# A change to a kernel

A Trainium2 kernel in raw Bass. Each change is traced through the code before it is run; then its result is given, and at the end why.

## The inputs

From the reference program:

~~~python
D_MODEL = 1024
BATCH = 1
SEQ = 512
DEPTH = 2
DEC_BATCH = 8
DEC_SEQ = 4
PAST_LEN = 256
PAGE_SIZE = 128
N_A = DEPTH // 2
N_B = DEPTH - N_A
RWKV_HEAD_DIM = 64
RWKV_HEADS = D_MODEL // RWKV_HEAD_DIM
DECAY_LORA = 64
AAA_LORA = 64
MV_LORA = 32
GATE_LORA = 160
NSA_HEADS = 16
NSA_KV_HEADS = 4
NSA_HEAD_DIM = D_MODEL // NSA_HEADS
NSA_GROUP = NSA_HEADS // NSA_KV_HEADS
CMP_STRIDE = 16
CMP_LEN = 32
CMP_R = CMP_LEN // CMP_STRIDE
CMP_HIDDEN = 256
SEL_BLOCK = 64
SEL_TOP = 16
WINDOW = 512
Q_BLOCK = 64
N_GROUPS = 4
GROUP_EXPERTS = 4
N_EXPERTS = N_GROUPS * GROUP_EXPERTS
EXPERT_TOP = 2
EXPERT_FF = 512
NORM_EPS = 1e-6
LNX_EPS = 64e-5
NEG = -1e30
kernel_name = 'yoco_rwkv7_nsa_hmoe_step'
~~~

## The kernel

This version passes the check below. Parts that the changes do not touch are left out, as marked.

~~~python
import concourse.bass as bass
from concourse import mybir
from contextlib import ExitStack
F32 = mybir.dt.float32
I32 = mybir.dt.int32
ALU = mybir.AluOpType
ACT = mybir.ActivationFunctionType
AX = mybir.AxisListType
D = 1024
KT = D // 128
SEQ = 512
DB, DS = 8, 4
NS = DB * DS
T = SEQ + NS
HALF = T // 2
NC = 1 + DB
PAIRS = 8
CH = 64
NCH = SEQ // CH
NQ = NCH // 2
G, HD, NH, HG = 4, 64, 16, 4
# ... lines 22 to 31 left out
def allocate(nc, ctx, io):
    B = Bufs()
    def sb(stack, name, shape, dt=F32):
        return stack.enter_context(nc.sbuf_tensor(name, shape, dt))
    B.ident = sb(ctx, "ident", [128, 128])
    B.ones = sb(ctx, "ones", [128, 128])
    B.upper = sb(ctx, "upper", [128, 128])
    B.zeros = sb(ctx, "zeros", [128, 256])
    B.idx = sb(ctx, "idx", [128, 16])
    B.pairs = [sb(ctx, f"pairs{l}", [128, 1], I32) for l in range(2)]
    B.eps_rms = sb(ctx, "eps_rms", [128, 1])
    B.eps_lnx = sb(ctx, "eps_lnx", [128, 1])
    B.xT = sb(ctx, "xT", [128, KT, T])
    B.fT = sb(ctx, "fT", [128, KT, T])
    B.vT = sb(ctx, "vT", [128, 5, 128])
    B.modT = sb(ctx, "modT", [128, 112, NC])
    B.coef = sb(ctx, "coef", [128, KT, NC])
    B.rstd = sb(ctx, "rstd", [128, T])
    B.tmp_s = sb(ctx, "tmp_s", [128, 2, NS])
    rw = ExitStack()
    B.blk_ones = sb(rw, "blk_ones", [128, 128])
    B.up2 = sb(rw, "up2", [128, 2, CH])
    B.low = sb(rw, "low", [128, CH])
    B.up16 = sb(rw, "up16", [128, CH])
    B.low16 = sb(rw, "low16", [128, CH])
    B.offu = {m: sb(rw, f"offu{m}", [128, CH]) for m in (16, 32)}
    B.id64 = sb(rw, "id64", [128, CH])
    B.s_up2 = sb(rw, "s_up2", [128, 2, NS])
    B.row_sel = sb(rw, "row_sel", [128, DB])
    B.row_v = sb(rw, "row_v", [128, 1])
    B.half_cols = sb(rw, "half_cols", [128, 4, KT])
    B.seg_start = sb(rw, "seg_start", [128, T])
    B.head_in = sb(rw, "head_in", [128, PAIRS, 16])
    B.mixed = sb(rw, "mixed", [128, D])
    B.mixed2 = sb(rw, "mixed2", [128, T])
    B.head_out, B.g2b = B.mixed[0:16].rearrange("k (p m) -> k p m", p=PAIRS), B.mixed[32:64]
    B.kinv, B.hg2 = B.mixed2[0:16], B.mixed2[32:64]
    B.fac = sb(rw, "fac", [128, PAIRS, NCH])
    B.facs = sb(rw, "facs", [128, PAIRS, DB])
    B.rkv = [sb(rw, f"rkv{i}", [128, KT, T]) for i in range(3)]
    B.hwa = sb(rw, "hwa", [128, T])
    B.hw, B.ha = B.hwa[0:64], B.hwa[64:128]
    B.hg = sb(rw, "hg", [128, T])
    B.wa2 = sb(rw, "wa2", [128, D])
    B.w2, B.a2 = B.wa2[0:64], B.wa2[64:128]
    B.g2 = sb(rw, "g2", [128, D])
    st = ExitStack()
    B.xt = sb(st, "xt", [128, 5, D])
    B.vs = sb(st, "vs", [128, 5, 128])
    B.low128 = sb(st, "low128", [128, 128])
    B.up128 = sb(st, "up128", [128, 2, 128])
    B.bm = {m: sb(st, f"bm{m}", [128, 128]) for m in (4, 16, 32)}
    B.cact = sb(st, "cact", [128, NC, KT])
    B.adaw = [sb(st, f"adaw{i}", [128, KT, 512]) for i in range(3)]
    B.adas = [sb(st, f"adas{i}", [NC, 512]) for i in range(2)]
    st.close()
    st = ExitStack()
    B.xx = sb(st, "xx", [128, KT, T])
    B.xm = [sb(st, f"xm{i}", [128, KT, T]) for i in range(2)]
    B.wp = [sb(st, f"wp{i}", [128, KT, 128]) for i in range(WP)]
    B.w1 = sb(st, "w1", [128, KT, 64])
    B.a1 = sb(st, "a1", [128, KT, 64])
    B.g1 = sb(st, "g1", [128, KT, 160])
    B.lasth = sb(st, "lasth", [128, NC, KT])
    B.lasto = sb(st, "lasto", [NC * KT, 128])
    st.close()
    st = ExitStack()
    B.p = {n: B.fT[:, i] for i, n in enumerate(("sg", "cum", "ta", "km", "kk", "e1", "e2", "en"))}
    B.AR = [sb(st, f"AR{i}", [128, 2, T]) for i in range(2)]
    B.BK = sb(st, "BK", [128, 2, T])
    B.tokV = [sb(st, f"tokV{i}", [128, NQ, 128]) for i in range(2)]
    B.tokk = [sb(st, f"tokk{i}", [128, NQ, 128]) for i in range(2)]
    B.tokb = [sb(st, f"tokb{i}", [128, NQ, 128]) for i in range(2)]
    B.AV = [sb(st, f"AV{i}", [128, NQ, 2, 2, HD]) for i in range(2)]
    B.U = sb(st, "U", [128, 2, NQ, CH])
# ... lines 107 to 115 stand in the diff
    B.RP = sb(st, "RP", [128, 2, NQ, CH])
    B.Y0 = sb(st, "Y0", [128, NQ, 2, HD])
    B.STh = sb(st, "STh", [128, NCH + 1, HD])
    B.yt = [sb(st, f"yt{i}", [128, 9, HD]) for i in range(2)]
    B.STs = [sb(st, f"STs{i}", [128, DB, HD]) for i in range(2)]
    B.stio = sb(st, "stio", [128, DB * 128])
    B.stin = B.stio[64:128].rearrange("i (b h j) -> i b h j", b=DB, h=2)
    B.stouts = B.stio[0:64].rearrange("i (b m) -> i b m", b=DB)
    B.stoutp = sb(st, "stoutp", [HD, 128])
    B.GT = sb(st, "GT", [128, 2, 64])
    B.XAR = sb(st, "XAR", [128, 2, 64])
    B.BKs = sb(st, "BKs", [128, HD])
    B.UV = sb(st, "UV", [128, HD])
    B.UVm = B.WU[:, 0:2].rearrange("p q h k j -> p (q h k) j")
    B.ysm = [sb(st, f"ysm{i}", [128, HD]) for i in range(2)]
    B.nmean = sb(st, "nmean", [128, 9])
    B.ssq = sb(st, "ssq", [128, 9])
    B.rstdy = sb(st, "rstdy", [128, 9])
# ... lines 134 to 137 left out
    B.ps = ctx.enter_context(nc.psum_tensor("bank", [128, 8, 512], F32))
    B.bank = [B.ps[:, i, :] for i in range(8)]
# ... lines 140 to 144 left out
    B.sem = sem
# ... lines 146 to 153 left out
def mod(B, layer, which):
    at = layer * 48 + which * KT
    return B.modT[:, at:at + KT, :]
def program(nc, io, out):
    ctx = ExitStack()
    with ctx:
        B = allocate(nc, ctx, io)
        S = B.sem
        block = ctx.enter_context(nc.Block())
        ident, bank = B.ident, B.bank
        @block.gpsimd
        def _(pool):
# ... lines 166 to 192 left out
            for h in range(2):
                keep(B.head_in[hs(h)], [[-2, PAIRS], [1, 16]], -h, 0, ALU.not_equal, 1.0)
# ... lines 195 to 197 left out
            link(pool.memset(B.seg_start[:, 0:SEQ:CH], 0.0))
# ... lines 199 to 359 left out
        def _(act):
# ... lines 361 to 369 left out
            for n in range(56):
# ... lines 371 to 382 left out
                if 32 <= n < 48 and h:
# ... lines 384 to 386 left out
                    act.activation((B.hwa, B.hg)[m % 2][:], B.rkv[1][:, m, :], ACT.Square, scale=vec(B, "k_k")[:, m:m + 1]).then_inc(S("ksq_ready"), 1)
# ... lines 388 to 391 left out
        def _(dve):
# ... lines 393 to 408 left out
            for h in range(2):
                r, c = at(h), at(h)
                dve.tensor_copy(B.up2[r], B.up128[r, :, c])
# ... lines 412 to 417 left out
            for Q in range(4):
                r = slice(32 * Q, 32 * Q + 32)
                dve.tensor_tensor(B.s_up2[r], B.up128[r, :, r], B.bm[4][r, r].unsqueeze(1).to_broadcast([32, 2, 32]), ALU.mult)
# ... lines 421 to 425 left out
            for m in (16, 32):
                dve.tensor_tensor(B.offu[m][:], B.offu[m][:], B.up2[:, 0, :], ALU.mult)
            dve.drain()
            for j in range(28):
                dve.wait_ge(S("ada_tr"), j + 1)
                bias = B.vT[:, 4, 4 * j:4 * j + 4].unsqueeze(2).to_broadcast([128, 4, NC])
# ... lines 432 to 440 left out
            hs = h[:, :, SEQ:T].rearrange("p k (b s) -> p k b s", s=DS)
            xs = B.xx[:, :, SEQ:T].rearrange("p k (b s) -> p k b s", s=DS)
            dve.tensor_tensor(xs[:, :, :, 1:DS], hs[:, :, :, 0:DS - 1], hs[:, :, :, 1:DS], ALU.subtract)
            dve.tensor_tensor(xs[:, :, :, 0], B.vT[:, 1, 0:64].rearrange("p (b k) -> p k b", k=KT), hs[:, :, :, 0], ALU.subtract)
            dve.tensor_copy(B.lasth[:, 0, :], h[:, :, SEQ - 1])
            dve.tensor_copy(B.lasth[:, 1:NC, :].rearrange("p n k -> p k n"), hs[:, :, :, DS - 1]).then_inc(S("lasth_ready"), 1)
# ... lines 447 to 460 left out
            dve.reciprocal(B.kinv, B.kinv).then_inc(S("kinv_ready"), 1)
# ... lines 462 to 464 left out
def act_norm(act, B, n):
    S = B.sem
    act.wait_ge(S("x_ready"), n) if n else act.wait_ge(S("in_ev"), 11)
    for k in range(KT):
        act.activation(B.fT[:, k], B.xT[:, k], ACT.Square).then_inc(S("norm_sq"), 1)
    act.wait_ge(S("norm_mm"), n + 1)
    for h in range(2):
        ins = act.activation(B.rstd[:, half(h)], B.bank[h][:, 0:HALF], ACT.Sqrt, bias=B.eps_rms[:, 0:1], scale=1.0 / D)
    ins.then_inc(S("norm_rt"), 1)
def act_scale(act, B, i, shift):
    S = B.sem
    for k in range(KT):
        act.wait_ge(S("norm_x"), KT * i + k + 1)
        x = B.fT[:, k, 0:SEQ]
        ins = act.activation(x, x, ACT.Identity, bias=shift[:, k, 0:1], scale=B.coef[:, k, 0:1])
    ins.then_inc(S("norm_rt"), 1)
def pe_norm_sum(pe, B, n):
    S = B.sem
# ... lines 483 to 487 left out
def dve_norm(dve, B, n, i, gain, shift, scale):
    S = B.sem
    g = vec(B, gain)
    if scale is not None:
        dve.scalar_tensor_tensor(out=B.coef[:], in0=scale, scalar=1.0, in1=g.unsqueeze(2).to_broadcast([128, KT, NC]),
                                 op0=ALU.add, op1=ALU.mult)
    if n is not None:
        dve.wait_ge(S("norm_rt"), ROOT_AT[n])
        dve.reciprocal(B.rstd[:], B.rstd[:])
    dve.drain()
    if scale is None:
# ... lines 499 to 501 left out
        return
    for k in range(KT):
        dve.tensor_tensor(B.fT[:, k], B.xT[:, k], B.rstd[:], ALU.mult).then_inc(S("norm_x"), 1)
    dve.drain()
    fs = B.fT[:, :, SEQ:T].rearrange("p k (b s) -> p k b s", s=DS)
    dve.tensor_tensor(fs, fs, B.coef[:, :, 1:NC].unsqueeze(3).to_broadcast([128, KT, DB, DS]), ALU.mult)
    dve.drain()
    dve.tensor_tensor(fs, fs, shift[:, :, 1:NC].unsqueeze(3).to_broadcast([128, KT, DB, DS]), ALU.add)
    dve.wait_ge(S("norm_rt"), SCALED_AT[i])
    dve.drain()
# ... lines 512 to 517 stand in the diff
    return slice(i * w, (i + 1) * w)
def chunk(q, r):
    return slice((2 * q + r) * CH, (2 * q + r + 1) * CH)
def pe_rwkv(pe, B):
# ... lines 522 to 535 stand in the diff
    for it in range(-1, PAIRS + 2):
# ... lines 537 to 551 stand in the diff
def dve_rwkv(dve, B):
    S = B.sem
    dve.wait_ge(S("rkv_ev"), 56)
    dve.memset(B.STh[:, 0], 0.0)
    dve.memset(B.XAR[:], 0.0)
    dve.memset(B.GT[:], 0.0)
    dve.drain()
    for Q in (1, 3):
        r = slice(32 * Q, 32 * Q + 32)
        dve.tensor_copy(B.GT[r, :, 32:64], B.ident[r, r].unsqueeze(1).to_broadcast([32, 2, 32]))
    for it in range(-1, PAIRS + 2):
        a, b, c, d = it + 1, it, it - 1, it - 2
        for s in range(8):
            dve.drain()
            if 0 <= b < PAIRS:
                dve_inverse(dve, B, b, s)
            if 0 <= c < PAIRS:
# ... lines 569 to 579 stand in the diff
    prep = a < PAIRS
    cs = slice(a * 128, (a + 1) * 128)
    if prep and s == 0:
        if a == 0:
            pe.wait_ge(S("lora2_loaded"), 64)
            pe.wait_ge(S("kinv_ready"), 1)
        if a >= 1:
            pe.wait_ge(S("st_in"), a)
        if a >= 2:
            pe.wait_ge(S("st_out_s_ev"), a - 1)
        if a >= 3:
# ... lines 591 to 594 left out
    if prep and s == 1:
# ... lines 596 to 599 left out
    if prep and s == 2:
# ... lines 601 to 605 left out
    if prep and s == 4:
        pe.wait_ge(S("tok_ev"), 2 * a + 1)
        pe.wait_ge(S("prep_dve"), 6 * a + 6)
        for i in range(2):
            for q in range(NQ):
                mm = pe.transpose(bank[5 + i][:, at(q, 128)], B.BK[:, i, at(q, 128)], ident[:])
        mm.then_inc(S("tok_mm"), 1)
    if prep and s == 5:
        pe.wait_ge(S("gram_ev"), 3 * a + 1)
        for q, h, r in UNITS4:
            mm = pe.matmul(bank[5 + h][hs(r), at(q, 128)], B.BK[hs(h), 0, chunk(q, r)], B.AR[a % 2][hs(h), :, chunk(q, r)], start=True, stop=True)
# ... lines 617 to 629 stand in the diff
            mm = pe.matmul(bank[5 + h][:, 0:HALF], B.g2b[:, cd], B.hg2[:, half(h)], start=False, stop=True)
        mm.then_inc(S("tail_mm"), 1)
def pe_second(pe, B, a, b, c, d, s):
    S, bank, ident = B.sem, B.bank, B.ident
    prep = a < PAIRS
    cs = slice(a * 128, (a + 1) * 128)
    if prep and s == 0:
        pe.wait_ge(S("prep_act"), 4 * a + 1)
        for h in range(2):
            mm = pe.matmul(bank[5 + h][:, 0:HALF], B.a2[:, cs], B.ha[:, half(h)], start=True, stop=True)
        mm.then_inc(S("prep_mm"), 1)
    if prep and s == 3:
        pe.wait_ge(S("prep_dve"), 6 * a + 4)
        pe.wait_ge(S("prep_dve"), 6 * a + 5)
        for i, src in enumerate([B.rkv[2][:, a], B.AR[a % 2][:, 0]]):
            for q in range(NQ):
                mm = pe.transpose(bank[5 + i][:, at(q, 128)], src[:, at(q, 128)], ident[:])
        mm.then_inc(S("tok_mm"), 1)
    if prep and s == 4:
        pe.wait_ge(S("tok_ev"), 2 * a + 2)
        for q, h, r in UNITS4:
            mm = pe.matmul(bank[5 + h][hs(r), at(q, 128)], B.BK[hs(h), 1, chunk(q, r)], B.AR[a % 2][hs(h), :, chunk(q, r)], start=True, stop=True)
            if q == NQ - 1:
                mm.then_inc(S("gram_mm"), 1)
    if 0 <= d < PAIRS and s == 5:
        if prep:
            pe.wait_ge(S("gram_ev"), 3 * a + 2)
# ... lines 657 to 663 stand in the diff
        for h in range(2):
            pe.matmul(bank[6][hs(h), 0:NS], B.yt[d % 2][hs(h), 8, :], ident[hs(h), 64 * h:64 * h + NS], start=True, stop=True).then_inc(S("tail_mm"), 1)
    if prep and s == 6:
        pe.wait_ge(S("gram_ev"), 3 * a + 3)
        pe.wait_ge(S("state_loaded"), 32 * (a + 1))
        for i in range(DB):
            mm = pe.transpose(bank[5][:, at(i)], B.stin[:, i].rearrange("i h j -> i (h j)"), ident[64:128, 64:128])
        mm.then_inc(S("st_in_mm"), 1)
    if s == 7:
        if 0 <= d < PAIRS:
            pe.wait_ge(S("pair_done"), d + 1)
        elif prep:
            pe.wait_ge(S("st_in"), a + 1)
# ... lines 677 to 679 left out
        if 0 <= b < PAIRS:
            pe.wait_ge(S("samp_ev"), 8 * (b + 1))
            for i in range(DB):
                mm = pe.transpose(bank[6 + i // 4][0:HD, at(i % 4, 128)], B.STs[b % 2][:, i], ident[:])
            mm.then_inc(S("st_out_s_mm"), 1)
def pe_inverse(pe, B, b, s):
    S, bank = B.sem, B.bank
    U, L, Lp, Tt, X, Ti = B.U, B.L, B.Lp, B.Tt[b % 2], B.X, B.Ti
    if s == 0:
        pe.wait_ge(S("gram_ev"), 3 * (b + 1))
# ... lines 690 to 693 left out
        if s in (1, 2, 3):
            pe.wait_ge(S("inv_act"), 5 * b + s)
        if s in (5, 7):
            pe.wait_ge(S("inv_act"), 5 * b + (s + 3) // 2)
        if s >= 2:
            pe.wait_ge(S("inv_dve"), 7 * b + s - 1)
    for q, h, r in UNITS4:
        p, i = hs(r), at(h * NQ + q)
        if s <= 2:
            if s < 2:
# ... lines 704 to 710 stand in the diff
            pe.matmul(bank[0][p, i], Tt[p, h, q], B.ident[p, p], start=True, stop=True)
            mm = pe.matmul(bank[1][p, i], L[p, h, q], Tt[p, h, q], start=True, stop=True)
        if s in (5, 7):
            mm = pe.matmul(bank[2][p, i], Ti[p, h, q], X[p, h, q], start=True, stop=True)
        if q == NQ - 1 and h == 1:
            mm.then_inc(S("inv_mm"), 1)
def act_inverse(act, B, b, s):
    S, bank = B.sem, B.bank
    flat = lambda t: t.rearrange("p h q t -> p (h q t)")
    if s in (0, 1, 2, 4, 6):
        act.wait_ge(S("inv_mm"), 16 * b + 2 * s + 2)
        if s < 2:
            act.activation(flat(B.U[:]), bank[0], ACT.Copy)
        if s == 0:
            act.activation(B.AV[b % 2][:, :, :, 1, :], bank[1].rearrange("p (h q i) -> p q h i", h=2, q=NQ), ACT.Copy)
        act.activation(flat(B.Lp[:] if s <= 2 else B.Ti), bank[2 if s <= 2 else 0], ACT.Copy).then_inc(S("inv_act"), 1)
def dve_inverse(dve, B, b, s):
    S, bank = B.sem, B.bank
# ... lines 729 to 734 left out
    if s in (4, 6):
        m = B.offu[16 if s == 4 else 32]
        dve.tensor_tensor(B.X.rearrange("p h q t -> p (h q) t"), bank[1].rearrange("p (n t) -> p n t", t=CH),
                          m[:].unsqueeze(1).to_broadcast([128, 8, CH]), ALU.mult).then_inc(S("inv_dve"), 1)
    if s in (5, 7):
        dve.tensor_tensor(Tt[:], quad(2), Tt[:], ALU.add).then_inc(S("inv_dve"), 1)
def pe_post(pe, B, c, s):
    S, bank = B.sem, B.bank
    x = c % 2
    if s == 0:
        pe.wait_ge(S("inv_dve"), 7 * (c + 1))
        pe.wait_ge(S("inv_act"), 5 * c + 1)
        if c >= 1:
            pe.wait_ge(S("post_dve"), 3 * c)
        for q, h, r in UNITS4:
            n = 2 * q + h
            mm = pe.matmul(bank[3 + n // 4][hs(r), at(n % 4, 128)], B.Tt[x][hs(r), h, q], B.AV[x][hs(r), q, h].rearrange("s k j -> s (k j)"),
                           start=True, stop=True)
            if n == 7:
# ... lines 754 to 766 stand in the diff
            mm = pe.matmul(bank[3 + r][hs(h), at(q)], B.WU[hs(r), q, h, 0], B.Rb[x][hs(r), h, q], start=True, stop=True)
            if q == NQ - 1:
                mm.then_inc(S("post_mm"), 1)
    if s == 3:
        pe.wait_ge(S("post_dve"), 3 * c + 2)
# ... lines 772 to 778 stand in the diff
    if 4 <= s <= 6:
        pe_chunk(pe, B, c, 2 * s - 5)
    if s == 7:
        pe.wait_ge(S("chunk_ev"), 7 * (c + 1))
        pe.wait_ge(S("post_act"), 2 * c + 2)
        for q, h, r in UNITS4:
            mm = pe.matmul(bank[3 + h][hs(r), at(q)], B.RP[hs(h), r, q], B.STh[hs(h), 2 * q + r], start=True, stop=True)
            if q == NQ - 1:
                mm.then_inc(S("post_mm"), 1)
def pe_chunk(pe, B, c, k):
    S = B.sem
    if k >= 2:
        pe.wait_ge(S("chunk_ev"), 7 * c + k - 1)
    for h in range(2):
        pe.matmul(B.bank[3][hs(h), 0:HD], B.At[hs(h), k % 2, k // 2], B.STh[hs(h), k], start=True, stop=True).then_inc(S("chunk_mm"), 1)
def dve_chunk(dve, B, c, k):
    S = B.sem
# ... lines 796 to 799 left out
def act_post(act, B, c, s):
    S = B.sem
    if s == 0:
        act.wait_ge(S("post_mm"), 16 * c + 2)
        act.activation(B.WU[:].rearrange("p q h k j -> p (q h k j)"), B.ps[:, 3:5, :].rearrange("p b n -> p (b n)"), ACT.Copy).then_inc(S("post_act"), 1)
    if s == 3:
        act.wait_ge(S("post_mm"), 16 * c + 12)
        act.activation(B.Y0[:].rearrange("p q h i -> p (q h i)"), B.bank[4], ACT.Copy).then_inc(S("post_act"), 1)
def dve_post(dve, B, c, s):
    S = B.sem
    x = c % 2
    pair = lambda lo: B.ps[:, 3:5, lo:lo + 256].rearrange("p r (q t) -> p r q t", q=NQ)
    if s == 1:
        dve.wait_ge(S("post_mm"), 16 * c + 6)
        dve.tensor_tensor(B.At[:].rearrange("p r q j -> p (r q) j"), B.ps[:, 3:5, 0:256].rearrange("p r (q j) -> p r q j", q=NQ),
                          B.id64[:].unsqueeze(1).to_broadcast([128, 8, HD]), ALU.add)
        fac = B.fac[:, c].rearrange("p (q r) -> p r q", r=2).unsqueeze(3).to_broadcast([128, 2, NQ, HD])
# ... lines 817 to 819 left out
    if s == 2:
        dve.wait_ge(S("post_mm"), 16 * c + 10)
# ... lines 822 to 824 left out
    if s == 7:
        dve.wait_ge(S("post_mm"), 16 * c + 16)
# ... lines 827 to 829 left out
def act_prep(act, B, a, s):
    S, P = B.sem, B.p
    both = lambda t: t.rearrange("p (h t) -> p h t", h=2)
    col = lambda i: B.half_cols[:, i, a:a + 1]
    if s == 0:
        act.wait_ge(S("prep_mm"), 4 * a + 1)
        act.activation(both(P["sg"]), B.ps[:, 5:7, 0:HALF], ACT.Tanh, bias=col(0), scale=0.5).then_inc(S("prep_act"), 1)
        if a >= 1:
            act.wait_ge(S("prep_dve"), 6 * (a - 1) + 6)
        act.activation(P["kk"], B.rkv[1][:, a], ACT.Identity, scale=vec(B, "k_k")[:, a:a + 1])
        act.wait_ge(S("prep_mm"), 4 * a + 2)
        act.activation(both(P["ta"]), B.ps[:, 5:7, 0:HALF], ACT.Tanh, bias=col(1), scale=0.5).then_inc(S("prep_act"), 1)
        act.drain()
        act.activation(P["km"], P["ta"], ACT.Identity, bias=col(3), scale=col(2)).then_inc(S("prep_act"), 1)
    if s == 1:
        act.wait_ge(S("prep_dve"), 6 * a + 1)
        act.activation(P["e1"], P["sg"], ACT.Exp, scale=-LOG_RATE)
        act.activation(P["e2"], P["cum"], ACT.Exp, scale=-LOG_RATE)
        act.activation(P["en"], P["cum"], ACT.Exp, scale=LOG_RATE)
        act.activation(B.fac[:, a], P["cum"][:, CH - 1:SEQ:CH], ACT.Exp, scale=-LOG_RATE)
        act.activation(B.facs[:, a], P["cum"][:, SEQ + DS - 1:T:DS], ACT.Exp, scale=-LOG_RATE).then_inc(S("prep_act"), 1)
    if s == 3:
        act.wait_ge(S("tok_mm"), 2 * a + 1)
        act.activation(B.tokV[a % 2][:].rearrange("p q m -> p (q m)"), B.bank[5], ACT.Copy)
        act.activation(B.AV[a % 2][:, :, :, 0, :], B.bank[6].rearrange("p (q h j) -> p q h j", q=NQ, h=2), ACT.Copy).then_inc(S("tok_ev"), 1)
    if s == 4:
        act.wait_ge(S("tok_mm"), 2 * a + 2)
        act.activation(B.tokk[a % 2][:].rearrange("p q m -> p (q m)"), B.bank[5], ACT.Copy)
        act.activation(B.tokb[a % 2][:].rearrange("p q m -> p (q m)"), B.bank[6], ACT.Copy).then_inc(S("tok_ev"), 1)
    if s == 6:
        act.wait_ge(S("st_in_mm"), a + 1)
        act.activation(B.STs[a % 2][:].rearrange("p b i -> p (b i)"), B.bank[5], ACT.Copy).then_inc(S("st_in"), 1)
def dve_prep(dve, B, a, s):
    S, P, ps = B.sem, B.p, B.ps
# ... lines 864 to 866 left out
    n8 = lambda t: t[:].rearrange("p h q t -> p (h q) t")
    m8 = lambda m: m.unsqueeze(1).to_broadcast([128, 8, CH])
    if s == 0:
        dve.wait_ge(S("prep_act"), 4 * a + 1)
        dve.tensor_scalar(P["sg"], P["sg"], 1.0, None, ALU.add)
        dve.drain()
        dve.tensor_tensor_scan(P["cum"], B.seg_start[:], P["sg"], 0.0, ALU.mult, ALU.add)
        dve.drain()
        dve.tensor_tensor(P["sg"], P["cum"], P["sg"], ALU.subtract).then_inc(S("prep_dve"), 1)
    if s == 1:
        dve.wait_ge(S("prep_act"), 4 * a + 3)
        dve.tensor_tensor(P["km"], P["km"], k, ALU.mult)
        dve.scalar_tensor_tensor(out=P["ta"], in0=P["ta"], scalar=1.0, in1=P["kk"], op0=ALU.add, op1=ALU.mult)
# ... lines 880 to 886 left out
    if s == 2:
# ... lines 888 to 891 left out
        dve.tensor_tensor(AR[:, 0, :], P["kk"], P["e1"], ALU.mult)
        dve.tensor_tensor(AR[:, 1, :], r, P["e2"], ALU.mult).then_inc(S("prep_dve"), 1)
    if s == 3:
        dve.tensor_tensor(BK[:, 0, :], P["km"], P["en"], ALU.mult)
        dve.tensor_tensor(BK[:, 1, :], P["ta"], P["en"], ALU.mult).then_inc(S("prep_dve"), 1)
    if s == 4:
        dve.wait_ge(S("gram_mm"), 12 * a + 4)
        g = ps[:, 5:7, :].rearrange("p h (q k t) -> p h q k t", q=NQ, k=2)
        dve.tensor_tensor(n8(B.U), g[:, :, :, 0], m8(B.up16[:]), ALU.mult)
        dve.tensor_tensor(n8(B.Rb[a % 2]), g[:, :, :, 1], m8(B.up2[:, 1]), ALU.mult).then_inc(S("gram_ev"), 1)
# ... lines 902 to 909 stand in the diff
        dve.tensor_tensor(n8(B.L), g, m8(B.low[:]), ALU.mult)
# ... lines 911 to 927 stand in the diff
        w, b = vec(B, "lnx_w")[:, d:d + 1], vec(B, "lnx_b")[:, d:d + 1]
        act.activation(f[:, 0:SEQ], B.bank[5], ACT.Identity, bias=b, scale=w)
        act.activation(f[:, SEQ:T], B.bank[6][:, 0:NS], ACT.Identity, bias=b, scale=w).then_inc(S("tail_act"), 1)
def dve_tail(dve, B, d, s):
    S, y = B.sem, B.yt[d % 2]
    if s == 0:
        dve.drain()
        dve.tensor_reduce(B.nmean[:], y[:], AX.X, ALU.add)
# ... lines 936 to 948 stand in the diff
        dve.tensor_tensor(B.rkv[0][:, d].rearrange("p (h t) -> p h t", h=2), B.ps[:, 5:7, 0:HALF], f.rearrange("p (h t) -> p h t", h=2),
                          ALU.mult).then_inc(S("pair_done"), 1)
def pe_sample(pe, B, b, s):
    S, bank, ident = B.sem, B.bank, B.ident
    ps, AR = bank[7], B.AR[b % 2]
    if s == 0:
        pe.wait_ge(S("st_in"), b + 1)
        if b >= 1:
            pe.wait_ge(S("st_out_s_ev"), b)
        for kind in range(2):
            for h in range(2):
                x, o = B.BK[hs(h), 1 - kind, SEQ:T], ps[64 * h + 32 * kind:64 * h + 32 * kind + 32]
                pe.matmul(o[:, 0:64], x, AR[hs(h), :, SEQ:T], start=True, stop=True)
                pe.matmul(o[:, 64:128], x, ident[hs(h), hs(h)], start=True, stop=True).then_inc(S("samp_mm"), 2)
        for h in range(2):
            pe.matmul(ps[hs(h), 128:192], B.rkv[2][hs(h), b, T - 64:T], ident[hs(h), hs(h)], start=True, stop=True)
        for i in range(DB):
            for h in range(2):
                mm = pe.matmul(ps[hs(h), 192 + 8 * i:200 + 8 * i], B.STs[b % 2][hs(h), i], AR[hs(h), :, SEQ + DS * i:SEQ + DS * i + DS],
# ... lines 968 to 970 left out
    if 1 <= s <= 4:
        pe.wait_ge(S("samp_ev"), 8 * b + s)
        for h in range(2):
            pe.matmul(ps[hs(h), 0:HD], B.XAR[hs(h), 0], ident[hs(h), hs(h)], start=True, stop=False)
            pe.matmul(ps[hs(h), 0:HD], B.GT[hs(h), 0], B.UV[hs(h)], start=False, stop=True).then_inc(S("samp_mm"), 1)
    if s == 5:
        pe.wait_ge(S("samp_ev"), 8 * b + 6)
        for h in range(2):
            pe.matmul(ps[hs(h), :], B.BKs[hs(h)], B.UVm[hs(h)].rearrange("p b i -> p (b i)"), start=True, stop=True).then_inc(S("samp_mm"), 1)
    if s == 6:
        pe.wait_ge(S("samp_ev"), 8 * b + 7)
        for h in range(2):
            pe.matmul(ps[hs(h), 0:HD], B.XAR[hs(h), 1], ident[hs(h), hs(h)], start=True, stop=False)
            pe.matmul(ps[hs(h), 0:HD], B.GT[hs(h), 1], B.UV[hs(h)], start=False, stop=True).then_inc(S("samp_mm"), 1)
def dve_sample(dve, B, b, s):
    S, ps = B.sem, B.bank[7]
# ... lines 987 to 996 left out
    if s == 4:
        dve.drain()
        dve.tensor_tensor(B.UVm, B.UV[:].unsqueeze(1).to_broadcast([128, DB, HD]), B.row_sel[:].unsqueeze(2).to_broadcast([128, DB, HD]),
                          ALU.mult).then_inc(S("samp_ev"), 1)
    if s == 5:
        st = B.STs[b % 2]
# ... lines 1003 to 1005 left out
        dve.tensor_tensor(st[:], st[:], B.facs[:, b].unsqueeze(2).to_broadcast([128, DB, HD]), ALU.mult).then_inc(S("samp_ev"), 1)
# ... lines 1007 to 1010 left out
    S = B.sem
# ... lines 1012 to 1029 left out
DOWN_REST = [(0, 0, 0, 768, 256), (1, 0, 256, 768, 128), (1, 1, 0, 896, 128), (2, 1, 128, 768, 256)]
def cols(i):
    return slice(i * 128, min((i + 1) * 128, T))
def allocate_moe(nc, B, sb):
    B.x_slots = nc.dram_tensor("x_slots", [SLOTS * C, D], F32, kind="Internal").ap()
    B.y_slots = nc.dram_tensor("y_slots", [SLOTS * C, D], F32, kind="Internal").ap()
    st = ExitStack()
    B.wr = sb(st, "wr", [128, KT, 20])
    B.br = sb(st, "br", [128, 20])
    B.lg = sb(st, "lg", [128, 5, 20])
    B.rt = {n: sb(st, f"rt_{n}", [128, 5, w]) for n, w in
            dict(gmax=1, eg=4, sum=1, rem=1, gm=4, sel=16, ing=4, v1=1, v2=1, o1=4, o2=4, in2=4, ew=1, w1=1, w2=1, eqt=4,
                 m1=16, m2=16, m=16, before=16, place=16, t16=16, over=16, pos=2).items()}
    B.pos = sb(st, "pos", [128, 5, 2], I32)
    B.cnt = {n: sb(st, f"cnt_{n}", [128, 16]) for n in ("count", "extra", "a", "b", "t", "base")}
    B.row_ok = sb(st, "row_ok", [128, 1])
    B.cmp = sb(st, "cmp", [128, SLOTS, 16])
    B.slot_ef = sb(st, "slot_ef", [128, SLOTS])
    B.slot_e = sb(st, "slot_e", [128, SLOTS], I32)
    B.pairs_f = sb(st, "pairs_f", [128, 1])
    B.ga = [sb(st, f"ga{i}", [128, D]) for i in range(4)]
    B.xs = [sb(st, f"xs{i}", [C, D]) for i in range(2)]
    B.hs = sb(st, "hs", [NS, D])
    B.ys = [sb(st, f"ys{i}", [128, YW]) for i in range(2)]
    B.xsT = sb(st, "xsT", [128, KT, C])
    B.act = sb(st, "act", [128, 3, 128])
    B.actT = sb(st, "actT", [128, 3, 128])
    B.wg = [sb(st, f"wg{i}", [128, KT, FF]) for i in range(2)]
    B.wu = [sb(st, f"wu{i}", [128, KT, FF]) for i in range(2)]
    B.wd = [sb(st, f"wd{i}", [128, 4, D]) for i in range(2)]
    B.wo = [sb(st, f"wo{i}", [128, KT, 128]) for i in range(4)]
    B.htok = B.ga + [B.hs]
# ... lines 1062 to 1065 left out
    S = B.sem
# ... lines 1067 to 1073 left out
    S = B.sem
# ... lines 1075 to 1084 left out
def add_gated(dve, B, ps, h, gate, m):
    dst = B.xT[:, m, half(h)]
    w = HALF if h == 0 else HALF - NS
    if h:
        dve.tensor_tensor(B.tmp_s[:, m % 2].rearrange("p (b s) -> p b s", s=DS), ps[:, w:HALF].rearrange("p (b s) -> p b s", s=DS),
                          gate[:, m, 1:NC].unsqueeze(2).to_broadcast([128, DB, DS]), ALU.mult)
# ... lines 1091 to 1094 left out
    S = B.sem
# ... lines 1096 to 1098 left out
def pool_zero_slots(pool, B):
    S = B.sem
    pool.wait_ge(S("last_ev"), 1)
    for rows in (B.x_slots, B.y_slots):
        for q in range(ZPARTS):
            n = min(128, SLOTS * C - q * 128)
            dst = rows[q * 128:q * 128 + n].rearrange("p (a c) -> p a c", c=256)
            pool.dma_start(dst, B.zeros[0:n].unsqueeze(1).to_broadcast([n, D // 256, 256])).then_inc(S("slots_zero"), 16)
def pool_moe(pool, B, l, regs):
    S = B.sem
# ... lines 1109 to 1125 left out
def sp_moe(sp, B, io, l, regs):
    S = B.sem
# ... lines 1128 to 1131 left out
    for src, n, w in [("moe_b_grp", 0, 4), ("moe_b_exp", 4, 16)]:
        sp.dma_start(B.br[:, n:n + w], io[src][l].rearrange("(a n) -> a n", a=1).to_broadcast([128, w])).then_inc(S("router_loaded"), 16)
# ... lines 1134 to 1166 left out
def pe_moe(pe, B, l, regs):
    S, bank, R = B.sem, B.bank, B.rt
# ... lines 1169 to 1187 left out
        mm = pe.matmul(bank[2][:, 80:96], B.ones[:], m[:, 4], start=q == 0, stop=q == 1)
# ... lines 1189 to 1197 left out
    def gate_or_up(w, ps, done):
        for k in range(KT):
# ... lines 1200 to 1203 left out
            for m in range(QT * k, QT * k + QT):
                q, kk = m // KT, m % KT
                mm = pe.matmul(ps[96:128, q * 128:(q + 1) * 128], B.xsT[:, kk, 32 * q:32 * q + 32], w[:, kk, GW:FF],
                               start=kk == 0, stop=kk == KT - 1)
# ... lines 1208 to 1210 left out
    def down(w):
        for step in range(8):
# ... lines 1213 to 1217 left out
            for m in (2 * step, 2 * step + 1):
                q, b2, at, col, n = DOWN_REST[m // 4]
                k = m % 4
                mm = pe.matmul(bank[4 + b2][96:128, at:at + n], act_piece(k, q), w[:, k, col:col + n], start=k == 0, stop=k == 3)
# ... lines 1222 to 1248 left out
    for q in range(10):
# ... lines 1250 to 1254 left out
        for k in range(4):
            kk = q % 2 * 4 + k
            mm = pe.transpose(bank[q % 8][:, k * 128:k * 128 + rows], B.ga[t % 2 * 2 + 1][0:rows, kk * 128:(kk + 1) * 128],
# ... lines 1258 to 1260 left out
    S, bank, R = B.sem, B.bank, B.rt
# ... lines 1262 to 1308 left out
def first_max(dve, R, value, top, out, n):
    dve.tensor_tensor(R["eqt"][:, :, 0:n], value, top[:].to_broadcast([128, 5, n]), ALU.is_equal)
# ... lines 1311 to 1317 left out
def dve_moe(dve, B, l, regs):
    S, bank, R, N = B.sem, B.bank, B.rt, B.cnt
# ... lines 1320 to 1327 left out
    tt(B.lg[:, 0:4], bank[2][:, 0:80].rearrange("p (t c) -> p t c", t=4), B.br[:].unsqueeze(1).to_broadcast([128, 4, 20]), ALU.add)
    tt(B.lg[0:NS, 4], bank[2][0:NS, 80:100], B.br[0:NS], ALU.add)
    dve.drain()
    dve.tensor_reduce(R["gmax"][:], B.lg[:, :, 0:4], AX.X, ALU.max)
    dve.drain()
    tt(R["eg"][:], B.lg[:, :, 0:4], R["gmax"][:].to_broadcast([128, 5, 4]), ALU.subtract).then_inc(S("route_step"), 1)
    first_max(dve, R, B.lg[:, :, 0:4], R["gmax"], R["gm"], 4)
    tt(R["sel"][:].rearrange("p t (g e) -> p t g e", g=4), B.lg[:, :, 4:20].rearrange("p t (g e) -> p t g e", g=4),
       R["gm"][:].unsqueeze(3).to_broadcast([128, 5, 4, 4]), ALU.mult)
    dve.drain()
    dve.tensor_reduce(R["ing"][:], R["sel"][:].rearrange("p t (g e) -> p t e g", g=4), AX.X, ALU.add)
    dve.drain()
    dve.tensor_reduce(R["v1"][:], R["ing"][:], AX.X, ALU.max)
# ... lines 1341 to 1344 left out
    dve.tensor_reduce(R["v2"][:], R["in2"][:], AX.X, ALU.max)
# ... lines 1346 to 1348 left out
    for m, o in [("m1", "o1"), ("m2", "o2")]:
        tt(R[m][:].rearrange("p t (g e) -> p t g e", g=4), R["gm"][:].unsqueeze(3).to_broadcast([128, 5, 4, 4]),
           R[o][:].unsqueeze(2).to_broadcast([128, 5, 4, 4]), ALU.mult)
# ... lines 1352 to 1361 left out
    dve.tensor_reduce(R["sum"][:], R["eg"][:], AX.X, ALU.add)
    dve.drain()
    dve.reciprocal(R["sum"][:], R["sum"][:])
# ... lines 1365 to 1367 left out
    dve.reciprocal(R["w1"][:], R["w1"][:])
# ... lines 1369 to 1391 left out
    tt(B.cmp[:, 0:n], upto[:].unsqueeze(1).to_broadcast([128, n, 16]), B.idx[:, 0:n].unsqueeze(2).to_broadcast([128, n, 16]), ALU.is_le)
    tt(N["base"][:], upto[:], N["extra"][:], ALU.subtract)
    dve.scalar_tensor_tensor(out=N["t"][:], in0=B.idx[:, 0:16], scalar=2.0, in1=over.to_broadcast([128, 16]), op0=ALU.mult, op1=ALU.is_lt)
    dve.drain()
    dve.tensor_reduce(B.slot_ef[:, 16:SLOTS], B.cmp[:, 0:n], AX.X, ALU.add)
    dve.tensor_reduce(B.pairs_f[:], N["t"][:], AX.X, ALU.add)
# ... lines 1398 to 1406 left out
    tt(R["place"][:], R["over"][:], N["base"][:].unsqueeze(1).to_broadcast([128, 5, 16]), ALU.mult)
    dve.drain()
    tt(R["place"][:], R["place"][:], B.idx[:, 0:16].unsqueeze(1).to_broadcast([128, 5, 16]), ALU.add)
# ... lines 1410 to 1413 left out
    for j, m in enumerate(["m1", "m2"]):
        tt(R["t16"][:], R["place"][:], R[m][:], ALU.mult)
        dve.drain()
        dve.tensor_reduce(R["pos"][:, :, j:j + 1], R["t16"][:], AX.X, ALU.add)
# ... lines 1418 to 1443 left out
    for t in range(6):
# ... lines 1445 to 1451 left out
        if t >= 1:
            for h in range(2):
# ... lines 1454 to 1461 left out
                else:
                    for k in range(4):
                        tmp = B.tmp_s[:, k % 2]
                        tt(tmp.rearrange("p (b s) -> p b s", s=DS), ps[:, k * 128:k * 128 + NS].rearrange("p (b s) -> p b s", s=DS),
                           gate[:, 4 * h + k, 1:NC].unsqueeze(2).to_broadcast([128, DB, DS]), ALU.mult)
# ... lines 1467 to 1471 left out
NCP, NCS = 31, 15
NCK = DB * NCS
# ... lines 1474 to 1514 left out
    B.kvtok = sb(kv, "kvtok", [128, 5, 1536])
    B.kT = sb(kv, "kT", [128, 2, 2, T])
    B.kcT = sb(kv, "kcT", [128, 2, NCK + NCP])
    B.vcs = sb(kv, "vcs", [NCK, G, HD])
    B.vcp = sb(kv, "vcp", [NCP, G, HD])
    B.tab = sb(kv, "tab", [128, TABLE_W])
    B.pages = sb(kv, "pages", [1, 16], I32)
# ... lines 1522 to 1626 left out
def pe_kv(pe, B):
# ... lines 1628 to 1639 left out
    for n in range(4):
        br, gp = n // 2, n % 2
        at = (2 + 2 * br) * 256 + gp * 128
        for t in range(4):
            mm = pe.transpose(bank[n][:, t * 128:(t + 1) * 128], B.kvtok[:, t, at:at + 128], ident[:])
        mm.then_inc(S("in_tr"), 1)
    for n in range(4):
        at = (2 + 2 * (n // 2)) * 256 + n % 2 * 128
        pe.transpose(bank[4][:, n * NS:(n + 1) * NS], B.kvtok[0:NS, 4, at:at + 128], ident[0:NS, 0:NS])
# ... lines 1649 to 1652 left out
    for z in range(2):
# ... lines 1654 to 1685 left out
        for g in range(G):
            r, gp = gslice(g)
            for part, w in [(0, NCK), (1, NCP)]:
                at = g * NCK if part == 0 else 4 * NCK + g * NCP
                for m in range(2):
                    if z == 0:
                        o = bank[5][r, gp * 151 + part * NCK:gp * 151 + part * NCK + w]
                        mm = pe.matmul(o, B.cw2[:, z, m, :], B.hid[:, m, at:at + w], start=m == 0, stop=m == 1)
                    else:
                        mm = pe.matmul(bank[5 + part][0:w, g * HD:(g + 1) * HD], B.hid[:, m, at:at + w], B.cw2[:, z, m, :],
# ... lines 1696 to 1738 left out
def pe_attend(pe, B):
    S, bank, ident = B.sem, B.bank, B.ident
    U = len(UNITS)
# ... lines 1742 to 1843 left out
    U = len(SUNITS)
# ... lines 1845 to 1854 left out
def act_kv(act, B):
# ... lines 1856 to 1870 left out
    for n in range(16):
# ... lines 1872 to 1874 left out
        act.activation(B.qT[:, n // 2, half(n % 2)], bank[n % 8][:, 0:HALF], ACT.Copy, scale=HD ** -0.5).then_inc(S("q_ev"), 1)
# ... lines 1876 to 1878 left out
    U = len(UNITS)
    for s in range(U + 2):
        if s % 4 == 3 and s > 4:
            act_store_head(act, B, s // 4 - 1)
        if s < U:
# ... lines 1884 to 1886 left out
            for br in range(2):
                v = B.sc[s % 3][:, br, 0:128 * (i + 1)]
                ins = act.activation(v, v, ACT.Exp, bias=B.nm[x][:, br:br + 1], accum_out=B.sm[x][:, br:br + 1])
# ... lines 1890 to 1906 left out
    U = len(SUNITS)
    for s in range(U + 2):
        if s < U:
            x = s % 2
            act.wait_ge(S("sc_ready"), NU + s + 1)
            for q, col in [(0, 1), (1, 2), (2, 0)]:
                v = s_probs(B, s)[q]
                ins = act.activation(v, v, ACT.Exp, bias=B.nm[x][:, col:col + 1], accum_out=B.sm[x][:, col:col + 1])
# ... lines 1915 to 1929 left out
def dve_kv(dve, B):
# ... lines 1931 to 1970 left out
    sel = table(B, "head_sel").unsqueeze(1).unsqueeze(3).to_broadcast([128, G, HG, 3])
# ... lines 1972 to 1975 left out
    for bq in range(2):
        ins = dve.tensor_reduce(B.gs[:, bq], B.gtmp[:, bq].rearrange("p (g h c) -> p g c h", g=G, h=HG), AX.X, ALU.add)
    ins.then_inc(S("gs_ready"), 1)
    dve_attend(dve, B)
def dve_attend(dve, B):
    S, bank = B.sem, B.bank
    U = len(UNITS)
    a0 = TABLE["dist_p"][0]
    for s in range(U + 1):
        if s < U:
# ... lines 1986 to 1994 left out
            dve.tensor_reduce(B.nm[x][:, 0:2], B.sc[s % 3][:, :, 0:nk], AX.X, ALU.max, negate=True).then_inc(S("sc_ready"), 1)
            if i == 0:
# ... lines 1997 to 2003 left out
                dve.tensor_reduce(B.nmc[:], C[:], AX.X, ALU.max)
                dve.drain()
                dve.tensor_tensor(C[:], C[:], B.nmc[:].unsqueeze(2).to_broadcast([128, 4, NCP]), ALU.subtract).then_inc(S("scc_ready"), 1)
        if s >= 1:
# ... lines 2008 to 2010 left out
            dve.reciprocal(B.sm[x][:, 0:2], B.sm[x][:, 0:2])
# ... lines 2012 to 2018 left out
            if i == 0:
                C = B.scc[h % 2]
                dve.wait_ge(S("expc_done"), h + 1)
                dve.tensor_reduce(B.smc[:], C[:], AX.X, ALU.add)
                dve.drain()
                dve.reciprocal(B.smc[:], B.smc[:])
# ... lines 2025 to 2029 left out
                dve.tensor_tensor(C[:], C[:], B.smc[:].unsqueeze(2).to_broadcast([128, 4, NCP]), ALU.mult).then_inc(S("pc_ready"), 1)
    U = len(SUNITS)
# ... lines 2032 to 2034 left out
    for s in range(U + 3):
        if s < U:
# ... lines 2037 to 2047 left out
            for q, col in [(0, 1), (1, 2), (2, 0)]:
                ins = dve.tensor_reduce(B.nm[x][:, col:col + 1], P[q], AX.X, ALU.max, negate=True)
            ins.then_inc(S("sc_ready"), 1)
        if s >= 1 and s - 1 < U:
# ... lines 2052 to 2054 left out
            dve.reciprocal(B.sm[x][:], B.sm[x][:])
# ... lines 2056 to 2176 left out
~~~

## The check

Each version is built for the chip and then run in the instruction-level simulator with its race detector on. The run must end, and the outputs must be finite and agree with the reference within bounds. A version can fail by a data race, a semaphore race, a deadlock, NaN or inf, wrong values, a read of memory that it has not written, or a refusal by the build. The simulator fills memory that was never written with NaN and refuses most reads of bytes that still belong to an earlier tile. The race detector takes semaphore waits and drains, with what follows from them, as order. Queue order serves between TensorE's matmuls and transposes, except in the row-tile case below; on another engine it does not order a compute instruction's write after an earlier compute instruction's read, whatever the distance. It also counts as data races, when nothing orders them, two engines on one PSUM bank and 32-partition quadrant, reads included; two matmuls from different row tiles of one tiling mode into one bank and quadrant; and two Pool instructions in which different Q7 cores both read or both write the same 16 partitions, the cores being counted from each operand's start partition. A wait on an engine's compute instruction covers its earlier compute instructions. Most reads of SBUF or PSUM bytes last written under another tensor's name are refused, padding included.

## Change 1, to the kernel above

~~~diff
--- before.py
+++ after.py
@@ -107,9 +107,11 @@
     B.Lp = sb(st, "Lp", [128, 2, NQ, CH])
     B.L = sb(st, "L", [128, 2, NQ, CH])
     B.Tt = [sb(st, f"Tt{i}", [128, 2, NQ, CH]) for i in range(2)]
+    B.ysq = sb(st, "ysq", [128, 9, HD])
     B.X, B.Ti = [B.p[n][:, 0:SEQ].rearrange("p (h q t) -> p h q t", h=2, q=NQ) for n in ("e1", "e2")]
     B.Rb = [sb(st, f"Rb{i}", [128, 2, NQ, CH]) for i in range(2)]
-    B.KR = [sb(st, f"KR{i}", [128, 2, NQ, 2, CH]) for i in range(2)]
+    B.Ak = sb(st, "Ak", [128, 2, NQ, CH])
+    B.Rk = [sb(st, f"Rk{i}", [128, 2, NQ, CH]) for i in range(2)]
     B.WU = sb(st, "WU", [128, NQ, 2, 2, HD])
     B.At = sb(st, "At", [128, 2, NQ, HD])
     B.DB = sb(st, "DB", [128, 2, NQ, HD])
@@ -512,6 +514,7 @@
     dve.nop().then_inc(S("norm_done"), 1)
 LOG_RATE = 0.5 * 2.718281828459045 ** -0.5
 UNITS4 = [(q, h, r) for q in range(NQ) for h in range(2) for r in range(2)]
+TILES4 = [(h, r) for h in range(2) for r in range(2)]
 def hs(h):
     return slice(h * HD, (h + 1) * HD)
 def at(i, w=HD):
@@ -522,14 +525,14 @@
     for it in range(-1, PAIRS + 2):
         a, b, c, d = it + 1, it, it - 1, it - 2
         for s in range(8):
-            pe_first(pe, B, a, c, d, s)
             if 0 <= b < PAIRS:
                 pe_inverse(pe, B, b, s)
             if 0 <= c < PAIRS:
                 pe_post(pe, B, c, s)
-            pe_second(pe, B, a, b, c, d, s)
+            pe_first(pe, B, a, c, d, s)
             if 0 <= b < PAIRS:
                 pe_sample(pe, B, b, s)
+            pe_second(pe, B, a, b, c, d, s)
             if 0 <= c < PAIRS and 3 <= s <= 5:
                 pe_chunk(pe, B, c, 2 * s - 4)
 def act_rwkv(act, B):
@@ -537,15 +540,13 @@
         a, b, c, d = it + 1, it, it - 1, it - 2
         for s in range(8):
             act.drain()
-            if 0 <= d < PAIRS and s == 6:
-                act_tail(act, B, d, s)
             if 0 <= b < PAIRS:
                 act_inverse(act, B, b, s)
             if 0 <= c < PAIRS:
                 act_post(act, B, c, s)
             if a < PAIRS:
                 act_prep(act, B, a, s)
-            if 0 <= d < PAIRS and s != 6:
+            if 0 <= d < PAIRS:
                 act_tail(act, B, d, s)
             if s == 7:
                 act_states(act, B, b, c)
@@ -569,11 +570,13 @@
                 dve_post(dve, B, c, s)
             if a < PAIRS:
                 dve_prep(dve, B, a, s)
+            if 0 <= d < PAIRS and s == 5:
+                dve_tail(dve, B, d, s)
             if 0 <= b < PAIRS:
                 dve_sample(dve, B, b, s)
             if 0 <= c < PAIRS and 3 <= s <= 5:
                 dve_chunk(dve, B, c, 2 * s - 4)
-            if 0 <= d < PAIRS:
+            if 0 <= d < PAIRS and s != 5:
                 dve_tail(dve, B, d, s)
 def pe_first(pe, B, a, c, d, s):
     S, bank, ident = B.sem, B.bank, B.ident
@@ -617,13 +620,13 @@
             if q == NQ - 1:
                 mm.then_inc(S("gram_mm"), 1)
     if prep and s == 6:
-        pe.wait_ge(S("tail_act"), 3 * d + 3) if d >= 0 else pe.wait_ge(S("gram_ev"), 3 * a + 2)
+        pe.wait_ge(S("tail_act"), 2 * d + 2) if d >= 0 else pe.wait_ge(S("gram_ev"), 3 * a + 2)
         for q, h, r in UNITS4:
             mm = pe.matmul(bank[5 + h][hs(r), at(q)], B.AR[a % 2][hs(h), 0, chunk(q, r)], B.BK[hs(h), 1, chunk(q, r)], start=True, stop=True)
             if q == NQ - 1:
                 mm.then_inc(S("gram_mm"), 1)
     if 0 <= d < PAIRS and s == 7:
-        pe.wait_ge(S("st_in"), a + 1) if prep else pe.wait_ge(S("tail_act"), 3 * d + 3)
+        pe.wait_ge(S("st_in"), a + 1) if prep else pe.wait_ge(S("tail_act"), 2 * d + 2)
         cd = slice(d * 128, (d + 1) * 128)
         for h in range(2):
             pe.matmul(bank[5 + h][:, 0:HALF], B.g2[:, cd], B.hg[:, half(h)], start=True, stop=False)
@@ -657,7 +660,7 @@
         else:
             pe.wait_ge(S("st_out_s_ev"), min(b, PAIRS))
             pe.wait_ge(S("st_out_p_ev"), min(c, PAIRS))
-        pe.wait_ge(S("tail_act"), 3 * d + 2)
+        pe.wait_ge(S("tail_dve"), 2 * d + 2)
         for q in range(NQ):
             mm = pe.transpose(bank[5][:, at(q, 128)], B.yt[d % 2][:, 2 * q:2 * q + 2, :].rearrange("p h i -> p (h i)"), ident[:])
         mm.then_inc(S("tail_mm"), 1)
@@ -704,7 +707,7 @@
                 pe.matmul(bank[0][p, i], Lp[p, h, q], U[p, h, q], start=True, stop=True)
             mm = pe.matmul(bank[2][p, i], U[p, h, q], Lp[p, h, q], start=True, stop=True)
         if s == 0:
-            mm = pe.matmul(bank[1][p, i], B.KR[b % 2][p, h, q, 0], B.tokV[b % 2][p, q, hs(h)], start=True, stop=True)
+            mm = pe.matmul(bank[1][p, i], B.Ak[p, h, q], B.tokV[b % 2][p, q, hs(h)], start=True, stop=True)
         if s in (1, 2, 3):
             mm = pe.matmul(bank[1][p, i], Lp[p, h, q], Tt[p, h, q], start=True, stop=True)
         if s in (4, 6):
@@ -754,13 +757,15 @@
                 mm.then_inc(S("post_mm"), 1)
     if s == 1:
         pe.wait_ge(S("post_act"), 2 * c + 1)
-        for q, h, r in UNITS4:
-            o, p = bank[3 + r][hs(h)], hs(r)
-            pe.matmul(o[:, at(q)], B.WU[p, q, h, 0], B.tokb[x][p, q, hs(h)], start=True, stop=True)
-            pe.matmul(o[:, at(NQ + q)], B.tokk[x][p, q, hs(h)], B.tokV[x][p, q, hs(h)], start=True, stop=False)
-            mm = pe.matmul(o[:, at(NQ + q)], B.tokb[x][p, q, hs(h)], B.WU[p, q, h, 1], start=False, stop=True)
-            if q == NQ - 1:
-                mm.then_inc(S("post_mm"), 1)
+        for q in range(NQ):
+            for h, r in TILES4:
+                pe.matmul(bank[3 + r][hs(h), at(q)], B.WU[hs(r), q, h, 0], B.tokb[x][hs(r), q, hs(h)], start=True, stop=True)
+            for h, r in TILES4:
+                pe.matmul(bank[3 + r][hs(h), at(NQ + q)], B.tokk[x][hs(r), q, hs(h)], B.tokV[x][hs(r), q, hs(h)], start=True, stop=False)
+            for h, r in TILES4:
+                mm = pe.matmul(bank[3 + r][hs(h), at(NQ + q)], B.tokb[x][hs(r), q, hs(h)], B.WU[hs(r), q, h, 1], start=False, stop=True)
+                if q == NQ - 1:
+                    mm.then_inc(S("post_mm"), 1)
     if s == 2:
         pe.wait_ge(S("post_dve"), 3 * c + 1)
         for q, h, r in UNITS4:
@@ -772,7 +777,7 @@
         pe_chunk(pe, B, c, 1)
         for q, h, r in UNITS4:
             o, p = bank[4][hs(r), at(2 * q + h)], hs(r)
-            pe.matmul(o, B.KR[x][p, h, q, 1], B.tokV[x][p, q, hs(h)], start=True, stop=False)
+            pe.matmul(o, B.Rk[x][p, h, q], B.tokV[x][p, q, hs(h)], start=True, stop=False)
             mm = pe.matmul(o, B.Rb[x][p, h, q], B.WU[p, q, h, 1], start=False, stop=True)
             if q == NQ - 1 and h == 1:
                 mm.then_inc(S("post_mm"), 1)
@@ -902,8 +907,9 @@
     if s == 5:
         dve.tensor_tensor(n8(B.Tt[a % 2]), n8(B.U), m8(B.id64[:]), ALU.add)
         dve.wait_ge(S("gram_mm"), 12 * a + 8)
-        dve.tensor_tensor(B.KR[a % 2][:].rearrange("p h q k t -> p (h q) (k t)"), ps[:, 5:7, :].rearrange("p h (q t) -> p (h q) t", q=NQ),
-                          B.up2[:].rearrange("p k t -> p (k t)").unsqueeze(1).to_broadcast([128, 8, 128]), ALU.mult).then_inc(S("gram_ev"), 1)
+        g = ps[:, 5:7, :].rearrange("p h (q k t) -> p h q k t", q=NQ, k=2)
+        dve.tensor_tensor(n8(B.Ak), g[:, :, :, 0], m8(B.up2[:, 0]), ALU.mult)
+        dve.tensor_tensor(n8(B.Rk[a % 2]), g[:, :, :, 1], m8(B.up2[:, 1]), ALU.mult).then_inc(S("gram_ev"), 1)
     if s == 6:
         dve.wait_ge(S("gram_mm"), 12 * a + 12)
         g = ps[:, 5:7, 0:256].rearrange("p h (q t) -> p h q t", q=NQ)
@@ -911,17 +917,9 @@
         dve.tensor_tensor(n8(B.Lp), g, m8(B.low16[:]), ALU.mult).then_inc(S("gram_ev"), 1)
 def act_tail(act, B, d, s):
     S, y = B.sem, B.yt[d % 2]
-    if s == 3:
+    if s == 4:
         act.wait_ge(S("tail_dve"), 2 * d + 1)
-        for g in range(9):
-            act.activation(B.p["kk"][:, at(g)] if g < 8 else B.p["sg"][:, 0:HD], y[:, g], ACT.Square, accum_out=B.ssq[:, g:g + 1])
-        act.drain()
         act.activation(B.rstdy[:], B.ssq[:], ACT.Sqrt, bias=B.eps_lnx[:, 0:1], scale=1.0 / HD).then_inc(S("tail_act"), 1)
-    if s == 5:
-        act.wait_ge(S("tail_dve"), 2 * d + 2)
-        for g in range(9):
-            ins = act.activation(y[:, g], y[:, g], ACT.Identity, scale=B.rstdy[:, g:g + 1])
-        ins.then_inc(S("tail_act"), 1)
     if s == 6:
         act.wait_ge(S("tail_mm"), 4 * d + 3)
         f = y[:].rearrange("p g i -> p (g i)")
@@ -936,13 +934,19 @@
         dve.drain()
         dve.tensor_scalar(B.nmean[:], B.nmean[:], -1.0 / HD, None, ALU.mult)
         dve.drain()
-        dve.tensor_tensor(y[:], y[:], B.nmean[:].unsqueeze(2).to_broadcast([128, 9, HD]), ALU.add).then_inc(S("tail_dve"), 1)
-    if s == 4:
-        dve.wait_ge(S("tail_act"), 3 * d + 1)
-        dve.reciprocal(B.rstdy[:], B.rstdy[:]).then_inc(S("tail_dve"), 1)
+        dve.tensor_tensor(y[:], y[:], B.nmean[:].unsqueeze(2).to_broadcast([128, 9, HD]), ALU.add)
+    if s == 3:
+        dve.tensor_tensor(B.ysq[:], y[:], y[:], ALU.mult)
+        dve.drain()
+        dve.tensor_reduce(B.ssq[:], B.ysq[:], AX.X, ALU.add).then_inc(S("tail_dve"), 1)
+    if s == 5:
+        dve.wait_ge(S("tail_act"), 2 * d + 1)
+        dve.reciprocal(B.rstdy[:], B.rstdy[:])
+        dve.drain()
+        dve.tensor_tensor(y[:], y[:], B.rstdy[:].unsqueeze(2).to_broadcast([128, 9, HD]), ALU.mult).then_inc(S("tail_dve"), 1)
     if s == 7:
         f = y[:].rearrange("p g i -> p (g i)")[:, 0:T]
-        dve.wait_ge(S("tail_act"), 3 * d + 3)
+        dve.wait_ge(S("tail_act"), 2 * d + 2)
         dve.tensor_tensor(f, f, B.rkv[1][:, d], ALU.add)
         dve.wait_ge(S("tail_mm"), 4 * d + 4)
         dve.drain()
~~~

### Trace

1. Hunks in order.
 - Allocation: `ysq` [128,9,64] is added. `KR` (two [128,2,4,2,64]) becomes one `Ak` and two `Rk`.
 - `TILES4` is added.
 - `pe_rwkv`: the order first, inverse, post, second, sample becomes inverse, post, first, sample, second.
 - `act_rwkv`: the early call of `act_tail` at s == 6 goes; the tail now follows `act_prep` at every s.
 - `dve_rwkv`: the tail at s == 5 moves ahead of `dve_sample`.
 - `pe_first`/`pe_second`: waits on `tail_act` are renumbered from 3 per pair to 2. Bank 5 transposes wait on `tail_dve` 2d+2.
 - `pe_inverse`/`pe_post`: reads move to `Ak` and `Rk`. The s == 1 matmuls are regrouped over banks 3 and 4.
 - `dve_prep` s == 5: one masked multiply becomes two.
 - Tails: squares, sums and the scaling of y move from ACT to DVE; ACT keeps the square root at s == 4 and the evacuation at s == 6.

2. Space: `KR` held 8192 bytes per partition; `Ak` plus `Rk` hold 2048 + 4096, and `ysq` holds 2304. Growth is 256 bytes, and the total cannot be formed with lines left out.

3. Is single-buffered `Ak` overwritten early? The DVE writes pair a at iteration a-1, s 5. PE reads it at iteration a, s 0, after `pe.wait_ge(S("gram_ev"), 3 * (b + 1))`. Pair a+1 is written at iteration a, s 5, after `dve.wait_ge(S("gram_mm"), 12 * a + 8)` for that later pair, and those matmuls are issued at s 5, behind the s 0 reads. The Trainium skill says matmuls complete in program order, so the wait covers the read. `Rk[c%2]` is read at iteration c+1, s 3, and rewritten for pair c+2 at iteration c+1, s 5, behind the same kind of wait.

4. The `dve_prep` view `"p h (q k t) -> p h q k t"` covers 4*2*64 = 512 columns of banks 5 and 6. Each multiply takes one PSUM input and one SBUF mask, as VectorE may, and writes fp32 SBUF. Between them both written buffers are whole before `gram_ev` rises.

5. Regrouped `pe_post` s 1: does a start clear another open group? For given (h, r) the bank is 3 + r and the partitions hs(h), so each of the four tiles owns its own bank and pair of quadrants. Per q the order there is a closed single matmul, then `start=True` on tokk, then the accumulating tokb. No start to that bank and quadrant falls between the last two. Bank 3 gets only row tile r = 0, bank 4 only r = 1, so row tiles do not meet. `post_mm` still gains 4.

6. Counters of the tail. `tail_dve`: one at s 3, one at s 5, so 2 per pair. `tail_act`: one at s 4, one at s 6, so 2 per pair. `tail_mm`: 1 + 2 at s 5, 1 at s 7. The printed waits 2d+1, 2d+2 and 4d+3 match.

7. Data of the new tail. y is centred at s 0, and `dve.drain()` opens each later s before s 3 squares it; a drain separates `ysq` from its reduction. ACT waits `tail_dve` 2d+1 before reading `ssq`; DVE waits `tail_act` 2d+1 before the reciprocal, drains, then scales y. PE waits `tail_dve` 2d+2 before transposing. `ssq` is rewritten a pair later, after DVE has waited for the square root that read it. These are ordered.

8. Queue order at s 0, first and middle trips. `pe_second` waits `prep_act` 4a+1. ACT reaches it past `act_inverse` (`inv_mm` 16b+2), `act_post` (`post_mm` 16c+2) and `prep_mm` 4a+1, all issued earlier on PE. `pe_sample` waits `st_in` b+1, set in the previous iteration at s 6. No cycle.

9. s 4 and s 5. `pe_second` s 4 waits `tok_ev` 2a+2; ACT first needs `inv_mm` 16b+10 and `tok_mm` 2a+2, both earlier on PE. At s 5 `pe_second` waits `tail_dve` 2d+2; DVE first needs `gram_mm` 12a+8 from `pe_first` s 5 and `tail_act` 2d+1 from ACT s 4. Moving the DVE tail ahead of `dve_sample` delays `samp_ev` past s 5 only, while `pe_sample` s 5 needs 8b+6, which the s 4 DVE work supplies by the count of the waits. This closes.

10. s 6. What stands ahead of the evacuation on ACT now? The order is `act_inverse`, `act_post` (nothing at s 6), `act_prep`, `act_tail`. `act_inverse` waits `inv_mm` 16b+14, supplied by `pe_inverse` s 6, now ahead of `pe_first`: that part closes. `act_prep` at s 6 begins `act.wait_ge(S("st_in_mm"), a + 1)`. Its increment is `mm.then_inc(S("st_in_mm"), 1)` in `pe_second` s 6. On PE, `pe_first` s 6 precedes `pe_second` s 6, and for d >= 0 opens with `pe.wait_ge(S("tail_act"), 2 * d + 2)`.

11. Numbers. At it = -1, 0, 1, d is negative and `pe_first` takes the `gram_ev` 3a+2 arm, so pairs a = 0, 1, 2 pass and `st_in_mm` reaches 3. At it = 2: a = 3, b = 2, c = 1, d = 0. ACT s 4 set `tail_act` to 1. At s 6 PE stands at `tail_act` >= 2. The second increment is the activation on `B.bank[6]` in `act_tail` s 6, queued behind `act_prep`, which waits `st_in_mm` >= 4. That fourth increment lies in `pe_second` s 6, behind PE's blocked wait. Is there another source of either? In the printed lines `tail_act` rises only in `act_tail`, and `st_in_mm` only in `pe_second`. Sequencers run their queues in order, and a wait does not let later instructions past. The removed `if 0 <= d < PAIRS and s == 6: act_tail(...)` had put the tail ahead of this wait; the new order closes a two-engine cycle.

12. DVE cannot break it: neither count is raised there. At it = 2, s 6, `dve_prep` waits `gram_mm` 12a+12 = 48, whose matmuls also lie behind PE's wait, so it joins the stall.

13. Weighing: the buffers, banks and counters traced hold, and no race shows before it = 2, s 6. The cycle is met on every schedule: PE waits for `tail_act` 2, ACT for `st_in_mm` 4, each increment sitting behind the other engine's wait. The forecast is a deadlock in the first iteration that has both a tail pair and a pair to prepare.

Verdict before the run: it deadlocks (chance of passing: 3 in 100).

### Result

The version deadlocked.

~~~text
DeadlockException: Deadlock detected!
simulate(): machine quiescent with 46 timeline(s) still parked — deadlock:
  core 0 I-13672: parked on SemWait { wait: SyncWait { sync_type: semaphore, id: 126, ant_name: Some("st_in_mm"), wait_mode: sem_ge_imm, wait_value: Some(4), wait_reg: None }, receive_overhead_ns: 8 }
  core 0 I-15794: parked on SemWait { wait: SyncWait { sync_type: semaphore, id: 186, ant_name: Some("gram_mm"), wait_mode: sem_ge_imm, wait_value: Some(48), wait_reg: None }, receive_overhead_ns: 7 }
  core 0 I-185: parked on SemWait { wait: SyncWait { sync_type: semaphore, id: 105, ant_name: Some("route_step"), wait_mode: sem_ge_imm, wait_value: Some(4), wait_reg: None }, receive_overhead_ns: 8 }
  core 0 I-4917: parked on SemWait { wait: SyncWait { sync_type: semaphore, id: 203, ant_name: Some("tail_act"), wait_mode: sem_ge_imm, wait_value: Some(2), wait_reg: None }, receive_overhead_ns: 29 }
[cut]
~~~

## Trying a fix

Steps 10 and 11 found this fault. ACT is parked on `st_in_mm` >= 4 in `act_prep`, PE on `tail_act` >= 2 in `pe_first`. The `gram_mm` 48 wait is the DVE stall of step 12. A repair must put the evacuation ahead of `act_prep`; one call there serves both tail steps.

~~~diff
--- before.py
+++ after.py
@@ -545,8 +545,8 @@
             if 0 <= c < PAIRS:
                 act_post(act, B, c, s)
+            if 0 <= d < PAIRS:
+                act_tail(act, B, d, s)
             if a < PAIRS:
                 act_prep(act, B, a, s)
-            if 0 <= d < PAIRS:
-                act_tail(act, B, d, s)
             if s == 7:
                 act_states(act, B, b, c)
~~~

At s 6 the tail needs only `tail_mm` 4d+3 from PE's s 5, and `inv_mm` 16b+14 ahead of it comes from `pe_inverse`, before `pe_first`. So `tail_act` 2d+2 rises and PE reaches `st_in_mm`. At s 4 the tail now precedes `act_prep`, but waits only for DVE's s 3. Counts and space stay the same. The remaining risk is a later fault in left-out lines, such as a buffer handover after the shifted allocation. Chance of passing: 87 in 100.

The patched version passed the check.

The pass confirms that running the tail ahead of `act_prep` removes the cycle; the patched version was not run on a chip. The patch cures the fault and keeps one tail call. It gives up the change's tail-after-`act_prep` order, and at s = 4 the token evacuations now queue behind the `tail_dve` wait, more order than the fault needs. "A repair must" is too strong: breaking the cycle on PE's side was not excluded.

## Why change 1 failed

The rule comes from the code: two in-order queues form a cycle when each engine waits for an increment queued behind the other engine's wait. Before the change, the early `act_tail` call at s = 6 put the evacuation ahead of `act_prep`. A chip would hang as well; the Trainium skill's page on debugging hangs lists unsatisfiable semaphore waits, and its PSUM page calls the ScalarE queue strict FIFO. Not run on a chip.

The trace in hindsight. The forecast before the first run was right, by the true cause. Steps 10 and 11 decided it, and step 12 explains the DVE stall. Step 8 leans on left-out lines for the `prep_mm` 4a+1 increment, and step 9 on left-out `samp_ev` increments "by the count of the waits". The patched version keeps the regrouped matmuls, `Ak` and `Rk`, and the new tail counters, so its pass bears out in the simulator the conclusions of steps 3 to 9 on them.

To carry over. When a reorder moves a producer later on one engine's queue, list each wait now ahead of it and check that no such wait is fed, directly or through a third engine, only from behind another engine's wait on that producer, in each iteration where both parts are active, beginning with the first.
